# A change to a kernel

A Trainium2 kernel in raw Bass. Each change is traced through the code before it is run; then its result is given, and at the end why.

## The inputs

From the reference program:

~~~python
D_MODEL = 1024
BATCH = 1
SEQ = 1024
DEPTH = 2
DEC_BATCH = 8
DEC_SEQ = 16
PAST_LEN = 512
CHUNK = 64
QBLOCK = 128
EPS = 1e-6
NEG = -1e30
CONV_W = 256
CONV_K = 3
MLA_HEADS = 4
Q_LORA = 256
KV_LORA = 128
QK_NOPE = 128
QK_ROPE = 64
V_HEAD = 128
MLA_W = MLA_HEADS * V_HEAD
MLA_THETA = 10000.0
MLA_SCALE = (QK_NOPE + QK_ROPE) ** -0.5
SWA_HEADS = 4
SWA_KV_HEADS = 2
SWA_G = SWA_HEADS // SWA_KV_HEADS
SWA_HD = 64
SWA_W = SWA_HEADS * SWA_HD
WINDOW = 128
SWA_CACHE = WINDOW - CHUNK
SWA_THETA = 150000.0
D_MIX = CONV_W + MLA_W + SWA_W
IN_SIZES = (CONV_W, CONV_W, CONV_W, CONV_W,
            Q_LORA, KV_LORA, QK_ROPE, MLA_W,
            SWA_HEADS * SWA_HD, SWA_KV_HEADS * SWA_HD, SWA_KV_HEADS * SWA_HD, SWA_W)
D_IN = sum(IN_SIZES)
kernel_name = "hybrid_stream_conv_mla_swasink_step"
_drawn_inputs = setup_inputs
def setup_inputs(seed: int = 0) -> dict:
    key = jax.random.key(seed)
    ks = jax.random.split(key, 21)
    def nrm(k, shape, scale):
        return jax.random.normal(k, shape, jnp.float32) * scale
    return {
        "x_prompt": nrm(ks[0], (BATCH, SEQ, D_MODEL), 1.0),
        "x_sample": nrm(ks[1], (DEC_BATCH, DEC_SEQ, D_MODEL), 1.0),
        "c_prompt": nrm(ks[2], (BATCH, D_MODEL), 1.0),
        "c_sample": nrm(ks[3], (DEC_BATCH, D_MODEL), 1.0),
        "cache_conv": nrm(ks[4], (DEPTH, DEC_BATCH, CONV_K - 1, CONV_W), 1.0),
        "cache_mla_ckv": nrm(ks[5], (DEPTH, DEC_BATCH, PAST_LEN, KV_LORA), 1.0),
        "cache_mla_krope": nrm(ks[6], (DEPTH, DEC_BATCH, PAST_LEN, QK_ROPE), 1.0),
        "cache_swa_k": nrm(ks[7], (DEPTH, DEC_BATCH, SWA_CACHE, SWA_KV_HEADS, SWA_HD), 1.0),
        "cache_swa_v": nrm(ks[8], (DEPTH, DEC_BATCH, SWA_CACHE, SWA_KV_HEADS, SWA_HD), 1.0),
        "norm_g": 1.0 + nrm(ks[9], (DEPTH, D_MODEL), 0.05),
        "w_mod": nrm(ks[10], (DEPTH, D_MODEL, 3 * D_MODEL), D_MODEL ** -0.5),
        "b_mod": nrm(ks[11], (DEPTH, 3 * D_MODEL), 0.01),
        "w_in": nrm(ks[12], (DEPTH, D_MODEL, D_IN), D_MODEL ** -0.5),
        "conv_w": nrm(ks[13], (DEPTH, CONV_K, CONV_W), CONV_K ** -0.5),
        "q_norm_g": 1.0 + nrm(ks[14], (DEPTH, Q_LORA), 0.05),
        "kv_norm_g": 1.0 + nrm(ks[15], (DEPTH, KV_LORA), 0.05),
        "w_uq": nrm(ks[16], (DEPTH, Q_LORA, MLA_HEADS * (QK_NOPE + QK_ROPE)), Q_LORA ** -0.5),
        "w_ukv": nrm(ks[17], (DEPTH, KV_LORA, MLA_HEADS * (QK_NOPE + V_HEAD)), KV_LORA ** -0.5),
        "swa_sink": nrm(ks[18], (DEPTH, SWA_HEADS), 1.0),
        "w_out": nrm(ks[19], (DEPTH, D_MIX, D_MODEL), D_MIX ** -0.5),
        "final_norm_g": 1.0 + nrm(ks[20], (D_MODEL,), 0.05),
    }
def setup_inputs(seed=0):
    import zlib
    import numpy as np
    out = dict(_drawn_inputs(seed))
    spreads = {}
    factors = {'cache_mla_krope': 3.418, 'q_norm_g': 8.0, 'swa_sink': 8.0}
    for name, (base, spread) in spreads.items():
        noise = np.random.default_rng([zlib.crc32(name.encode()), seed]).standard_normal(out[name].shape)
        drawn = base * np.exp(spread * noise) if base else spread * noise
        out[name] = __import__('jax').numpy.asarray(drawn.astype(out[name].dtype))
    for name, factor in factors.items():
        out[name] = (out[name] * factor).astype(out[name].dtype)
    return out
~~~

## The kernel

This version passes the check below. Parts that the changes do not touch are left out, as marked.

~~~python
import numpy as np
import concourse.bass as bass
from concourse import mybir
F32 = mybir.dt.float32
F32R = mybir.dt.float32r
BF16 = mybir.dt.bfloat16
ACT = mybir.ActivationFunctionType
ALU = mybir.AluOpType
AX = mybir.AxisListType
P = 128
D = 1024
KD = D // P
DEPTH = 2
SEQ, NB, TS = 1024, 8, 16
NTOK = SEQ + NB * TS
TILES = NTOK // P
ST = TILES - 1
PAST = 512
BLK = 384
NBLK = NTOK // BLK
# ... lines 21 to 23 left out
HEADS = 4
# ... lines 25 to 31 left out
NIN, NOUT = 2 * len(PAIRS), KD
# ... lines 33 to 40 left out
def plan_loads(last):
# ... lines 42 to 53 left out
    for x, slot in zip(loads, slots):
        landed[slot] += 16 * {"out": 3, "again": 3}.get(x[0], 2 if x in (("in", CV_H), ("next", 0)) else 1)
        plan[x] = (slot, landed[slot])
    plan[("in", 0)], plan[("in", 1)] = (0, 0), (1, 0)
    return loads, plan, landed
# ... lines 59 to 67 stand in the diff
        nonlocal job, unit
        units = len(keys)
        groups.append(dict(kind=kind, idx=idx, jobs=list(range(job, job + jobs)), keys=keys,
# ... lines 71 to 80 stand in the diff
UNIT_OF = {n: g for g in GROUPS for n in g["units"]}
# ... lines 82 to 97 stand in the diff
    SLOT_FREE[_j] = GROUP_OF[_same[-1]]["units"][-1] if _same else None
def plan_steps():
    steps, done, row = [], {"exp": -1, "norm": -1, "turn": -1, "scores": -1}, None
    def put(what, i):
        steps.append((what, i))
        if what in done:
            done[what] = i
    def exps(upto):
        while done["exp"] < min(upto, done["scores"]):
            j = done["exp"] + 1
            if SLOT_FREE[j] is not None and SLOT_FREE[j] > done["turn"]:
                return
            put("exp", j)
# ... lines 111 to 178 stand in the diff
DVE_STEPS, ACT_STEPS = 196, 50
class Signal:
    def __init__(self, nc, name, per, first=0):
        self.sem, self.per, self.name, self.first = nc.alloc_semaphore(name), per, name, first
    def at(self, layer, k):
        return layer * self.per + k + self.first
class Lane:
    def __init__(self, eng, layer, own=None):
        self.eng, self.layer, self.own, self.count = eng, layer, own, {}
    def link(self, ins, sig=None):
        sig = sig or self.own
        ins.then_inc(sig.sem, 1)
        begun = sig.per - sig.first if self.layer == -1 else 0
        self.count[sig.name] = self.count.get(sig.name, begun) + 1
        self.eng.wait_ge(sig.sem, sig.at(self.layer, self.count[sig.name]))
def build(nc, io):
    H_AT, X_AT, G_AT, RAW_AT, SPL_AT, TAB_AT, ZT_AT, SM_AT = (
        0, 73728, 115200, 152064, 168448, 184832, 194048, 203424)
    base = -(-nc.sbuf_base // 32) * 32
    def at(name, off, shape, dt=F32):
        return nc.alloc_sbuf_tensor_at(name, shape, dt, offset=base + off)
# ... lines 200 to 204 left out
    cq = at("cq", X_AT, [P, 2, NTOK])
    ckvT = at("ckvT", X_AT + 9216, [P, NTOK])
    ckv = at("ckv", X_AT + 13824, [P, TILES, P])
    krT = at("krT", X_AT + 18432, [P, NTOK])
# ... lines 209 to 215 stand in the diff
    w_hi = [at(f"w_hi{s}", SPL_AT + 8192 * s, [P, KD, P], F32R) for s in range(2)]
    w_lo = [at(f"w_lo{s}", SPL_AT + 8192 * s + 4096, [P, KD, P], F32R) for s in range(2)]
    for s in range(4):
# ... lines 219 to 227 left out
    w_uv = at("w_uv", ZT_AT + 4608, [P, HEADS, P])
# ... lines 229 to 235 left out
    qas = at("qas", ZT_AT + 2048, [P, NB, 64])
# ... lines 237 to 241 left out
    probs_lo = at("probs_lo", H_AT, [P, 6, 1024])
    probs_hi = at("probs_hi", X_AT + 23040, [P, 2, 1024])
    qa = at("qa", H_AT + 24576, [P, HEADS, NTOK])
    qr = at("qr", H_AT + 43008, [P, 2, NTOK])
# ... lines 246 to 254 stand in the diff
    sv_half = [at("sv_half0", X_AT + 13824, [P, 4, P]), at("sv_half1", X_AT + 15872, [P, 3, P])]
    probs_p = [at(f"probs_p{i}", TAB_AT + 2048 * i, [P, HEADS, P]) for i in range(2)]
    pT_p = [at(f"pT_p{i}", TAB_AT + 4096 + 2048 * i, [P, 2, 2 * P]) for i in range(2)]
    small = [SM_AT]
# ... lines 259 to 268 left out
    mod = sm("mod", [P, 3, KD, 1 + NB])
# ... lines 270 to 282 left out
    qrs = sm("qrs", [P, PAIRS_S, 64])
# ... lines 284 to 299 left out
    psum = nc.alloc_psum_tensor("psum", [P, 8, 512], F32)
# ... lines 301 to 310 left out
    mlc_in = [sg(f"mla_cache_landed{b}", 16 * 3) for b in range(PAIRS_S)]
# ... lines 312 to 354 left out
    q_lo = sg("queries_lo_ready", ST - SPLIT_FROM)
# ... lines 356 to 359 left out
    qa_c = sg("q_latent_copied_by_scalar", HEADS * NBLK // 2)
    qa_v = sg("q_latent_copied_by_vector", HEADS * NBLK // 2)
    qas_ok = sg("q_latent_sample_ready", 2)
    qrs_ok = sg("q_rope_sample_ready", 1)
    score = sg("scores_ready", NJOBS)
    negmax = sg("negmax_ready", NJOBS)
    expd = sg("exp_ready", NJOBS)
    p_ok = sg("probs_ready", NJOBS)
    pt_T = sg("probs_turned", NUNITS)
    pt_c = [sg("probs_turned_copied_by_scalar", COPIER.count(0)), sg("probs_turned_copied_by_vector", COPIER.count(1))]
    pv = sg("values_weighted", NUNITS)
# ... lines 371 to 379 left out
    ol_c = sg("latent_out_copied", len(GROUPS))
    conv_ok = sg("convolution_gated", 1)
    uv_mm = sg("mla_out_summed", TILES)
    uv_ok = sg("mla_gated", TILES)
# ... lines 384 to 415 left out
    def tile(t):
        return slice(t * P, (t + 1) * P)
# ... lines 418 to 421 left out
    HALVES = (slice(0, 64), slice(64, 128))
# ... lines 423 to 440 left out
            return s, src, lambda w: w[:, :, :].rearrange("p k (a d) -> p k a d", a=2)
        return s, r[:, :, (c % 2) * P:(c % 2 + 1) * P], lambda w: w[:, :, :]
    def job_width(j):
# ... lines 444 to 453 stand in the diff
    local_t = psum[:, 6:8, 2 * P:4 * P]
    local_v = psum[:, 6, 2 * P:4 * P]
    with nc.Block() as block:
        @block.sync
        def _(sp):
            sp.dma_start(ident[:], io["c_ident"]).then_inc(s_const.sem, 16)
            sp.dma_start(masks_f[:], io["c_masks"]).then_inc(s_const.sem, 16)
            sp.dma_start(crow[0:1, :], io["c_prompt"]).then_inc(s_c.sem, 16)
            sp.dma_start(crow[1:1 + NB, :], io["c_sample"]).then_inc(s_c.sem, 16)
# ... lines 463 to 465 left out
            sp.dma_start(tok[:, ST, :], io["x_sample"].rearrange("b t d -> (b t) d")).then_inc(s_tok[2].sem, 16)
            def load_pair(layer, i, slot):
                c0, w = PAIRS[i]
                src = io["w_in"][layer].rearrange("(k p) n -> p k n", p=P)[:, :, c0:c0 + w]
                for ks in ((slice(4, 8), slice(0, 4)) if i == CV_H else (slice(0, KD),)):
                    sp.dma_start(raw[:, slot, ks, 0:w], src[:, ks]).then_inc(w_in[slot].sem, 16)
            def load_vectors(layer):
                sp.dma_start(vectors[:], io["vectors"][layer]).then_inc(vec_in.sem, 16)
            load_vectors(0)
            for half in range(2):
                src = io["w_mod"][0].rearrange("(k p) n -> p k n", p=P)
                for i in range(2):
                    for a in range(2):
                        at_ = D * a + 512 * half
# ... lines 480 to 482 left out
            sp.dma_start(tab[:], io["c_rope"][0]).then_inc(tab_in.sem, 16)
# ... lines 484 to 487 left out
            def layer(L, last):
                lane = Lane(sp, L)
                loads, plan, _ = plans[last]
                def free(x):
                    kind, i = x
                    if kind in ("in", "out", "again"):
                        sp.wait_ge(lo_w.sem, lo_w.at(lane.layer, 2 * i + {"in": 0, "out": NIN, "again": NIN + NOUT}[kind]))
                    elif kind == "uq":
                        sp.wait_ge(qr_mm.sem, qr_mm.at(lane.layer, 2 * NBLK))
# ... lines 497 to 502 left out
                def load(x):
                    kind, i = x
                    slot = plan[x][0]
                    before = [y for y in [("in", 0), ("in", 1)] + loads[:loads.index(x)] if plan[y][0] == slot][-1]
                    free(before)
                    sem = w_in[slot].sem
                    if kind in ("gate", "next"):
                        lm, col = (L, 2 * D + 256 * i) if kind == "gate" else (L + 1, 256 * i)
                        src = io["w_mod"][lm].rearrange("(k p) n -> p k n", p=P)[:, :, col:col + 256]
                        for ks in ((slice(4, 8), slice(0, 4)) if col == 0 else (slice(0, KD),)):
                            sp.dma_start(raw[:, slot, ks], src[:, ks]).then_inc(sem, 16)
# ... lines 514 to 517 left out
                    elif kind == "ukv":
                        sp.dma_start(w_qkT[:], io["w_qkT"][L]).then_inc(sem, 16)
                    elif kind == "uq":
                        sp.dma_start(w_uqr[:], io["w_uqr"][L]).then_inc(sem, 16)
                    else:
                        cols = slice(256 * i, 256 * i + 256)
                        src = io["w_out"][L, 0:768].rearrange("(k p) n -> p k n", p=P)[:, :, cols]
                        for kv in range(2):
                            src2 = io["w_out"][L, 768 + 128 * kv:896 + 128 * kv].rearrange(
                                "(g p) n -> p g n", g=2)[:, :, cols]
                            sp.dma_start(raw[HALVES[kv], slot, 6:8, :], src2).then_inc(sem, 16)
                        sp.dma_start(raw[:, slot, 0:6, :], src).then_inc(sem, 16)
                def rope_table(which, used):
# ... lines 531 to 545 stand in the diff
                        rope_table(1, 1)
                    elif x_ == ("in", CV_H):
                        sp.wait_ge(svt_c.sem, svt_c.at(lane.layer, 3))
                        for i, w in enumerate((4, 3)):
# ... lines 550 to 553 left out
                for i in range(2):
                    sp.dma_start(sv_s[i][0:CH], io["cache_swa_v"][L, i]).then_inc(sws_in.sem, 16)
                    for j in range(4):
                        b = 4 * i + j
                        sp.dma_start(sv_s[i][CH:OWN_KEYS, j, :], sv[TS * b:TS * b + TS, ST, :]).then_inc(sws_in.sem, 16)
                sp.wait_ge(score_p.sem, score_p.at(lane.layer, 6))
                sp.dma_start(sk_s[:], io["cache_swa_kT"][L]).then_inc(sws_in.sem, 16)
                load(("uq", 0))
                load(("ukv", 0))
                sp.wait_ge(lat_ok.sem, lat_ok.at(lane.layer, 2 * NBLK))
                sp.dma_start(io["mla_ckvT"][L], ckvT[:]).then_inc(outs.sem, 16)
                sp.dma_start(io["mla_kropeT"][L], krT[0:64, :]).then_inc(outs.sem, 16)
                sp.dma_start(io["swa_kT"][L], skT[:, SEQ - CH:NTOK]).then_inc(outs.sem, 16)
                sp.dma_start(io["swa_v"][L], sv[:, ST - 1:TILES, :]).then_inc(outs.sem, 16)
                sp.wait_ge(z_dve.sem, z_dve.at(lane.layer, 2 * CV_B + 1))
                sp.dma_start(io["conv_stateT"][L], state[:]).then_inc(outs.sem, 16)
                sp.wait_ge(pv_p.sem, pv_p.at(lane.layer, TILES))
                rope_table(0, 4)
                sp.wait_ge(conv_ok.sem, conv_ok.at(lane.layer, 1))
# ... lines 573 to 579 stand in the diff
                    todo.append((when[before], load, x_))
                for _, do, what in sorted(todo, key=lambda e: e[0]):
                    do(what)
# ... lines 583 to 589 left out
                if last:
                    sp.dma_start(fing[:], io["final_norm_g"].unsqueeze(0).broadcast_to([P, D])).then_inc(s_fing.sem, 16)
# ... lines 592 to 595 left out
                sp.dma_start(tab[:], io["c_rope"][0]).then_inc(tab_in.sem, 16)
# ... lines 597 to 620 left out
        def _(pool):
# ... lines 622 to 662 left out
        def _(pe):
# ... lines 664 to 748 left out
            def layer(L, last):
                lane = Lane(pe, L)
                plan = plans[last][1]
                def modulation(kind, i, sig):
                    s, count = plan[(kind, i)]
                    pe.wait_ge(w_in[s].sem, w_in[s].at(lane.layer, count))
# ... lines 755 to 766 left out
                def chunk(c, s):
                    pe.wait_ge(lo_w.sem, lo_w.at(lane.layer, c - 1))
                    pe.wait_ge(z_dve.sem, z_dve.at(lane.layer, c - 1))
                    products(s, [(n, 3 * s + n) for n in range(NBLK)], range(KD)).then_inc(z_done.sem, 1)
# ... lines 771 to 790 left out
                def first_out():
                    pe.wait_ge(lo_w.sem, lo_w.at(lane.layer, NIN))
                    pe.wait_ge(z_dve.sem, z_dve.at(lane.layer, NIN))
                    for n in range(2):
                        for half in range(2):
                            pe.wait_ge(lo_h.sem, lo_h.at(lane.layer, 2 + 2 * n + half + 1))
                            for s in range(2):
# ... lines 798 to 803 stand in the diff
                    s = k % 2
                    products(w_slot(NIN + k), [(n, 3 * s + n) for n in range(2)], range(KD)).then_inc(z_done.sem, 1)
                def out_b(j, spread=False):
                    k = ORDER_B[j]
                    c = NIN + k + (NOUT if j >= 6 else 0)
                    if j == 0:
                        pe.wait_ge(lo_h.sem, lo_h.at(lane.layer, 2 + 2 * NBLK))
# ... lines 811 to 853 left out
                def local_scores(t):
# ... lines 855 to 868 left out
                    for i in range(2 if t < ST else 0):
                        for a in range(2):
# ... lines 871 to 873 left out
                            for kv, half in enumerate(HALVES):
                                to = local_s[HALVES[a], kv, P * i:P * i + P]
# ... lines 876 to 890 left out
                def local_weigh(t):
# ... lines 892 to 894 left out
                    for b in range(NB if t == ST else 0):
                        i, j = divmod(b, 4)
                        for kv, half in enumerate(HALVES):
                            to = local_v[half, :].rearrange("p (g t) -> p g t", g=2)[:, :, TS * b:TS * b + TS]
# ... lines 899 to 917 left out
                def query_weights(k):
                    if k == 0:
                        s, count = plan[("ukv", 0)]
# ... lines 921 to 946 left out
                s_uq, count = plan[("uq", 0)]
                pe.wait_ge(w_in[s_uq].sem, w_in[s_uq].at(lane.layer, count))
# ... lines 949 to 977 left out
                def all_latent_queries():
                    for copied in (qa_c, qa_v):
                        pe.wait_ge(copied.sem, copied.at(lane.layer, HEADS * NBLK // 2))
                bank7 = [qa_v, HEADS * NBLK // 2]
                def free_bank7():
                    pe.wait_ge(bank7[0].sem, bank7[0].at(lane.layer, bank7[1]))
# ... lines 984 to 994 stand in the diff
                            half = HALVES[i % 2]
                            all_latent_queries()
                            pe.matmul(out[:, 0:w], qa[:, i, tile(t)], ckvT[:, 0:w], start=True, stop=False)
                            pe.matmul(out[:, 0:w], qr[half, i // 2, tile(t)], krT[half, 0:w], start=False, stop=False)
                        elif i == 0:
                            pe.wait_ge(key_lo.sem, key_lo.at(lane.layer, 2))
                            pe.wait_ge(q_st.sem, q_st.at(lane.layer, t - SPLIT_FROM + 1))
                        for a in range(0, w if t >= SPLIT_FROM else 0, 512):
                            b = min(a + 512, w)
                            for n, (q, k) in enumerate(((qa_hi[t % 2][:, i, :], ckv_hi), (qa_hi[t % 2][:, i, :], ckv_lo),
                                                        (qa_lo[t % 2][:, i, :], ckv_hi),
                                                        (qst[t % 2][:, i % 2, i // 2, :], kr_hi),
                                                        (qst[t % 2][:, i % 2, i // 2, :], kr_lo))):
                                pe.matmul(out[:, a:b], q, k[:, a:b], start=(n == 0), stop=(n == 4 and b < w))
                        mm = pe.matmul(out[:, w - CH:w], half_rows[0:1, :], band_mask[0:1, :],
                                       start=False, stop=True)
                    else:
                        pe.wait_ge(mlc_in[t].sem, mlc_in[t].at(lane.layer, 16 * 3))
# ... lines 1013 to 1022 stand in the diff
                                           block_mask, start=False, stop=True)
                    mm.then_inc(score.sem, 1)
                def turn_probs(n):
# ... lines 1026 to 1031 left out
                    if i == 0:
                        pe.wait_ge(p_ok.sem, p_ok.at(lane.layer, g["jobs"][-1] + 1))
# ... lines 1034 to 1036 left out
                            mm = pe.transpose(out[:, tile(k % 4)], probs(g["jobs"][0])[:, tile(k)], ident[:])
                    else:
                        for h in range(HEADS):
                            mm = pe.transpose(out[:, tile(h)], probs(g["jobs"][h])[:, tile(i)], ident[:])
                    mm.then_inc(pt_T.sem, 1)
                def weigh(n):
                    g = UNIT_OF[n]
                    i = g["units"].index(n)
                    gi = GROUPS.index(g)
                    last_one = i == len(g["units"]) - 1
                    if i == 0 and gi:
                        pe.wait_ge(ol_c.sem, ol_c.at(lane.layer, gi))
                    pe.wait_ge(pt_c[COPIER[n]].sem, pt_c[COPIER[n]].at(lane.layer, COPIES[n]))
                    if g["kind"] == "mla_s":
                        if i == 0:
                            mm = pe.matmul(psum[:, 6, 0:P], ckv[:, ST, :], pT[:, n % 3, 0:P], start=True, stop=False)
# ... lines 1053 to 1059 stand in the diff
                        mm = pe.matmul(psum[:, 6, :], ckv[:, g["keys"][i], :], pT[:, n % 3, :], start=(i == 0), stop=last_one)
# ... lines 1061 to 1073 stand in the diff
                rows = 0
                for what, i in STEPS:
                    if what == "scores":
# ... lines 1077 to 1100 left out
                for k in range(2, NOUT):
                    if k == 5:
                        pe.wait_ge(uv_ok.sem, uv_ok.at(lane.layer, TILES))
# ... lines 1104 to 1121 left out
        def _(act):
# ... lines 1123 to 1139 left out
            def modulate(lane, n, half):
                cols = slice(n * BLK, min(n * BLK + BLK, SEQ))
                ks = slice(4 * half, 4 * half + 4)
                act.wait_ge(scaled_x.sem, scaled_x.at(lane.layer, 3 + 2 * half + n if n < 2 else half + 1))
                for k in range(4 * half, 4 * half + 4):
                    ins = act.activation(h_hi[:, k, cols], scaled[:, k, cols], ACT.Identity, bias=mod[:, 0, k, 0:1])
                if n == NBLK - 1:
                    act.wait_ge(h_smp.sem, h_smp.at(lane.layer, half + 1))
                    ins = act.activation(h_hi[:, ks, SEQ:NTOK], scaled[:, ks, SEQ:NTOK], ACT.Copy)
# ... lines 1149 to 1157 left out
            for c in range(2):
                _, src, view = w_views(c, False)
# ... lines 1160 to 1168 left out
            def layer(L, last):
# ... lines 1170 to 1174 left out
                def rotate(src, pick, sig):
                    for i, (a, b) in enumerate(QUADS):
                        ins = act.activation(pick(rot[a:a + 32, :]), src[b:b + 32], ACT.Copy)
# ... lines 1178 to 1265 left out
                def exps(j):
                    s = slot_of(j)
                    act.wait_ge(negmax.sem, negmax.at(lane.layer, j + 1))
                    if SLOT_FREE[j] is not None:
                        act.wait_ge(pt_T.sem, pt_T.at(lane.layer, SLOT_FREE[j] + 1))
                    lane.link(act.activation(p_view(j), s_view(j), ACT.Exp, bias=nmax[:, s, 0:1], scale=MLA_SCALE,
                                             accum_out=psum_p[:, s, 0:1]), expd)
# ... lines 1273 to 1291 stand in the diff
                    lane.link(act.activation(ckv_hi[:], ckvT[:], ACT.Copy), key_hi)
# ... lines 1293 to 1299 stand in the diff
                    act.wait_ge(qa_v.sem, qa_v.at(lane.layer, HEADS * NBLK // 2))
                    lane.link(act.activation(qa_hi[t % 2][:], qa[:, :, tile(t)], ACT.Copy))
                    for a, half in enumerate(HALVES):
                        lane.link(act.activation(qst[t % 2][half, a], qr[half, :, tile(t)], ACT.Copy), q_hi if a else None)
                def stack_q(t):
                    act.wait_ge(q_lo.sem, q_lo.at(lane.layer, t - SPLIT_FROM + 1))
# ... lines 1306 to 1308 left out
                for what, i in STEPS:
# ... lines 1310 to 1317 left out
                    elif what == "copy" and COPIER[i] == 0:
                        act.wait_ge(pt_T.sem, pt_T.at(lane.layer, i + 1))
                        if i >= 3:
                            act.wait_ge(pv.sem, pv.at(lane.layer, i - 2))
# ... lines 1322 to 1335 stand in the diff
                act.wait_ge(lo_h.sem, lo_h.at(lane.layer, 2 + 2 * NBLK))
                for c in range(NIN + 2, NIN + 6):
                    split_w(c)
# ... lines 1339 to 1378 left out
        def _(dve):
# ... lines 1380 to 1382 left out
            dve.tensor_tensor(pick[:], ident[:, 0:1 + NB], ident[:, 32:33 + NB], ALU.add).then_inc(s_pick.sem, 1)
# ... lines 1384 to 1388 left out
            dve.scalar_tensor_tensor(csil[:], csil[:], 1.0, crow[:], ALU.add, ALU.mult).then_inc(s_cs.sem, 1)
# ... lines 1390 to 1430 left out
            def x_scale(lane, n, half):
                dve.wait_ge(bc_x.sem, bc_x.at(lane.layer, n + 2 if n < 2 else 1))
                cols = slice(n * BLK, min(n * BLK + BLK, SEQ))
                r = psum[:, 6 + n % 2, 0:BLK]
                ks = slice(4 * half, 4 * half + 4)
                for k in range(4 * half, 4 * half + 4):
                    ins = dve.scalar_tensor_tensor(scaled[:, k, cols], x[:, k, cols], amul[:, k, 0:1],
# ... lines 1438 to 1452 left out
            def lo_x(lane, n, half):
                ks = slice(4 * half, 4 * half + 4)
                cols = slice(n * BLK, min(n * BLK + BLK, SEQ))
                dve.wait_ge(hi_h.sem, hi_h.at(lane.layer, 9 + 2 * half + n if n < 2 else half + 1))
                for k in range(4 * half, 4 * half + 4):
                    ins = dve.scalar_tensor_tensor(h_lo[:, k, cols], scaled[:, k, cols], mod[:, 0, k, 0:1],
                                                   h_hi[:, k, cols].bitcast(F32), ALU.add, ALU.subtract)
                if n == NBLK - 1:
                    ins = dve.tensor_tensor(h_lo[:, ks, SEQ:NTOK], scaled[:, ks, SEQ:NTOK],
# ... lines 1462 to 1487 left out
            def layer(L, last):
# ... lines 1489 to 1492 left out
                cp = lambda *a, sig=None: lane.link(dve.tensor_copy(*a), sig)
                def split_w(c, load=None):
                    _, src, view = w_views(c, last, load)
# ... lines 1496 to 1534 left out
                for c in range(NIN):
# ... lines 1536 to 1567 left out
                    elif pair == CV_C:
                        up, us = u[:, j, 0:2 + SEQ], u[:, j, 2 + SEQ:].rearrange("p (b t) -> p b t", t=TS + 2)
# ... lines 1570 to 1628 left out
                for m in range(4):
                    latent_query(2 * m + 1)
# ... lines 1631 to 1647 stand in the diff
                    lane.link(dve.tensor_reduce(smax[:, s, 0:1], s_view(j), AX.X, ALU.max))
                    ts(nmax[:, s, 0:1], smax[:, s, 0:1], -MLA_SCALE, None, ALU.mult, sig=negmax)
                def normalise(j):
                    s = slot_of(j)
                    dve.wait_ge(expd.sem, expd.at(lane.layer, j + 1))
                    lane.link(dve.reciprocal(rinv[:, s, 0:1], psum_p[:, s, 0:1]))
                    ts(p_view(j), p_view(j), rinv[:, s, 0:1], None, ALU.mult, sig=p_ok)
                def gate_mla(t):
                    g = mix[:, 2:6, tile(t)]
                    stt(g, psum[:, 7, :].rearrange("p (h t) -> p h t", h=HEADS), 0.5, g, ALU.mult, ALU.mult, sig=uv_ok)
                n_uv = turned_rows = 0
                for what, i in STEPS:
# ... lines 1660 to 1663 left out
                    elif what == "split_q":
                        dve.wait_ge(q_hi.sem, q_hi.at(lane.layer, i - SPLIT_FROM + 1))
                        if i > SPLIT_FROM:
                            dve.wait_ge(q_st.sem, q_st.at(lane.layer, i - SPLIT_FROM))
                        tt(qa_lo[i % 2][:], qa[:, :, tile(i)], qa_hi[i % 2][:].bitcast(F32), ALU.subtract)
# ... lines 1669 to 1674 stand in the diff
                        normalise(i)
                    elif what == "split":
                        split_w(i)
                    elif what == "copy" and COPIER[i] == 1:
                        dve.wait_ge(pt_T.sem, pt_T.at(lane.layer, i + 1))
                        if i >= 3:
                            dve.wait_ge(pv.sem, pv.at(lane.layer, i - 2))
                        w = P if i == UNIT_OF[i]["units"][0] and UNIT_OF[i]["kind"] == "mla_s" else 512
                        cp(pT[:, i % 3, 0:w], psum[:, 5, 0:w], sig=pt_c[1])
# ... lines 1684 to 1690 stand in the diff
                        else:
                            dve.wait_ge(next_mm.sem, next_mm.at(lane.layer, i - N_GATE + 1))
                        cp(modrow[:], psum[:, 7, 0:256], sig=row_c)
                    elif what == "modT" and (i < N_GATE or not last):
# ... lines 1695 to 1697 left out
                        if i < N_GATE:
                            m = i
                            tt(mod[:, 2, 2 * m:2 * m + 2], sums,
                               spread(vec[:, V_BMOD + 16 + 2 * m:V_BMOD + 18 + 2 * m], 1 + NB), ALU.add, sig=gate_c)
                        else:
                            m = i - N_GATE
# ... lines 1704 to 1709 stand in the diff
                def residual_a(k):
                    dve.wait_ge(z_done.sem, z_done.at(lane.layer, NIN + k + 1))
# ... lines 1712 to 1788 left out
def constants():
    masks = np.zeros((NB, 3 * P + CH), np.float32)
    for b in range(NB):
        own = np.arange(P) // TS == b
# ... lines 1793 to 1807 left out
def kernel(**inputs):
# ... lines 1809 to 1811 left out
    arrays, io = {}, {}
# ... lines 1813 to 1833 left out
    for name, a in named.items():
        arrays[f"in_{name}"] = a
        io[name] = nc.dram_tensor(f"in_{name}", a.shape, mybir.dt.from_np(a.dtype), kind="ExternalInput").ap()
    for name, shape in _OUTS:
        io[name] = nc.dram_tensor(f"out_{name}", shape, F32, kind="ExternalOutput").ap()
# ... lines 1839 to 1849 left out
~~~

## The check

Each version is built for the chip and then run in the instruction-level simulator with its race detector on. The run must end, and the outputs must be finite and agree with the reference within bounds. A version can fail by a data race, a semaphore race, a deadlock, NaN or inf, wrong values, a read of memory that it has not written, or a refusal by the build. The simulator fills memory that was never written with NaN and refuses most reads of bytes that still belong to an earlier tile.

## Change 1, to the kernel above

~~~diff
--- before.py
+++ after.py
@@ -59,9 +59,12 @@
 V_G, V_BMOD, V_QG, V_KVG, V_CONV, V_ROWS = 0, 8, 32, 34, 35, 41
 V_SINK = V_ROWS + 2 * 2 * NB
 V_ALL = V_SINK + 2 * HEADS
-SLOTS = 8
+SLOTS = 9
 SPLIT_FROM = 3
 PAIRS_S = NB // 2
+ORDER = (("p", 2), ("p", 0), ("p", 1), ("p", 3), ("s", 0), ("p", 4), ("s", 1), ("p", 5), ("s", 2), ("p", 6), ("s", 3),
+         ("p", 7))
+P_ORDER = [i for kind, i in ORDER if kind == "p"]
 def plan_attention():
     groups, job, unit = [], 0, 0
     def add(kind, idx, jobs, keys):
@@ -71,10 +74,11 @@
                            units=list(range(unit, unit + units))))
         job += jobs
         unit += units
-    for t in range(ST):
-        add("mla_p", t, HEADS, list(range(t + 1)))
-    for b in range(PAIRS_S):
-        add("mla_s", b, 1, ["own", "past"])
+    for kind, i in ORDER:
+        if kind == "p":
+            add("mla_p", i, HEADS, list(range(i + 1)))
+        else:
+            add("mla_s", i, 1, ["own", "past"])
     return groups, job, unit
 GROUPS, NJOBS, NUNITS = plan_attention()
 GROUP_OF = {j: g for g in GROUPS for j in g["jobs"]}
@@ -82,16 +86,27 @@
 COPIER = [n % 2 for n in range(NUNITS)]
 COPIES = [COPIER[:n + 1].count(COPIER[n]) for n in range(NUNITS)]
 LAST = len(GROUPS) - 1
-MOD_AT = {(1, 1): 0, (2, 1): 1, (3, 1): 2, (3, 3): 3, (4, 1): 4, (4, 3): 5, (5, 1): 6, (5, 3): 7, (6, 1): 8,
-          (6, 4): 9, (7, 1): 10, (7, 4): 11}
+MOD_AT = {(0, 1): 0, (2, 1): 1, (3, 1): 2, (3, 3): 3, (5, 1): 4, (5, 3): 5, (7, 1): 6, (7, 3): 7, (7, 5): 8,
+          (9, 1): 9, (9, 3): 10, (9, 5): 11}
+INDEX = {key: gi for gi, key in enumerate(ORDER)}
+SPLIT_AT = {1: 3, 2: 4, INDEX["s", 0]: 5, INDEX["s", 1]: 6, INDEX["s", 2]: 7}
+NEXT_P = {gi: min((i for i in range(gi + 1, len(ORDER)) if ORDER[i][0] == "p"), default=None) for gi in range(len(ORDER))}
+UP_OF = [gi for gi, (kind, i) in enumerate(ORDER) if kind == "p" or i == PAIRS_S - 1]
 LOCAL_FROM = 2 * CV_H - 2
 OWN_KEYS = CH + TS
 def slot_of(j):
     g = GROUP_OF[j]
     i = g["jobs"].index(j)
     if g["kind"] == "mla_p":
-        return ((2, 3, 6, 7), (4, 5, 0, 1))[g["idx"] % 2][i]
-    return 2 + g["idx"] % 2
+        return ((2, 3, 6, 7), (4, 5, 0, 1))[side(g["idx"])][i]
+    return SLOTS - 1
+def side(t):
+    return P_ORDER.index(t) % 2
+def banks_of(j):
+    small = sum(HEADS for t in P_ORDER[:4])
+    return (j % 4,) if j < small else (2 * (j % 2), 2 * (j % 2) + 1)
+BANKS_FREE = {_j: max((_i for _i in range(_j) if set(banks_of(_i)) & set(banks_of(_j))), default=None)
+              for _j in range(NJOBS)}
 SLOT_FREE = {}
 for _j in range(NJOBS):
     _same = [i for i in range(_j) if slot_of(i) == slot_of(_j)]
@@ -111,68 +126,75 @@
     def norms(upto):
         while done["norm"] < min(upto, done["exp"]):
             put("norm", done["norm"] + 1)
+    def stack(t):
+        if ("stack_q", t) not in steps:
+            put("stack_q", t)
     def scores():
         g = GROUP_OF[done["scores"] + 1]
-        if g["kind"] == "mla_p" and g["idx"] >= SPLIT_FROM and g["jobs"][0] == done["scores"] + 1:
-            put("stack_q", g["idx"])
+        if g["kind"] == "mla_p" and g["idx"] >= SPLIT_FROM:
+            stack(g["idx"])
         put("scores", done["scores"] + 1)
         put("maxima", done["scores"])
-    scores()
-    scores()
-    while done["scores"] <= GROUPS[0]["jobs"][-1]:
-        exps(done["scores"] - 1)
+    def may_score():
+        j = done["scores"] + 1
+        return j < NJOBS and (BANKS_FREE[j] is None or BANKS_FREE[j] <= done["exp"])
+    def turn(n):
+        if done["turn"] < n:
+            put("turn", n)
+            put("copy", n)
+    for j in range(GROUPS[1]["jobs"][-1] + 1):
         scores()
-    exps(GROUPS[0]["jobs"][-1])
+        exps(j)
+        norms(j - 1)
     norms(GROUPS[0]["jobs"][-1])
     for gi, g in enumerate(GROUPS):
-        ahead = GROUPS[gi + 1]["jobs"][-1] + 1 if gi < LAST else NJOBS - 1
-        js = list(range(done["scores"] + 1, min(ahead, NJOBS - 1) + 1))
         units = g["units"]
-        at = [len(units) * i // len(js) for i in range(len(js))]
-        if gi == 1:
-            put("split_keys", 0)
-        if SPLIT_FROM <= gi + 2 < ST:
-            put("split_q", gi + 2)
+        to = NEXT_P[gi]
+        ahead = NJOBS - 1 if to in (None, LAST) else GROUPS[to]["jobs"][-1] + (ORDER[to + 1][0] == "p")
+        js = range(done["scores"] + 1, ahead + 1)
+        at = [max(len(units) - 1, 1) * i // len(js) for i in range(len(js))]
+        if gi in SPLIT_AT:
+            put("split_q", SPLIT_AT[gi])
+        if gi == 2:
+            put("samples", 0)
         for q, n in enumerate(units):
-            if q == 0:
-                for _ in range(at.count(0)):
-                    exps(done["scores"] - 1)
+            for _ in range(at.count(q)):
+                exps(done["scores"])
+                if may_score():
                     scores()
-                put("turn", n)
-                put("copy", n)
-                if gi and GROUPS[gi - 1]["kind"] == "mla_p":
-                    put("up", gi - 1)
-            else:
-                for _ in range(at.count(q)):
-                    if done["exp"] < done["scores"] - 1:
-                        exps(done["scores"] - 1)
-                    if done["exp"] >= done["scores"] - 1:
-                        scores()
-                if (gi, q) in MOD_AT:
-                    put("mod", MOD_AT[gi, q])
-                    row = MOD_AT[gi, q]
-            if q + 1 < len(units):
-                put("turn", n + 1)
-                put("copy", n + 1)
+            if (gi, q) in MOD_AT:
+                put("mod", MOD_AT[gi, q])
+                row = MOD_AT[gi, q]
+            turn(n)
+            if (gi, q) == (0, 1):
+                put("split_keys", 0)
+            if n < units[-1]:
+                turn(n + 1)
+            elif gi < LAST and done["exp"] >= GROUPS[gi + 1]["jobs"][-1]:
+                norms(GROUPS[gi + 1]["jobs"][-1])
+                turn(n + 1)
+            if q == 0 and gi - 1 in UP_OF:
+                put("up", gi - 1)
             put("weigh", n)
             if n == units[-1]:
                 put("out", gi)
+            if q == 0 and gi in SPLIT_AT:
+                stack(SPLIT_AT[gi])
             if row is not None and ((gi, q) not in MOD_AT or n == units[-1]):
                 put("modT", row)
                 row = None
             before = done["exp"]
             exps(done["scores"])
             norms(before)
-        while js and done["scores"] < js[-1]:
-            exps(done["scores"] - 1)
+            if gi == LAST and q in (3, 5):
+                put("split", NIN + q // 4)
+        while done["scores"] < ahead:
+            exps(done["scores"])
+            assert may_score()
             scores()
         if gi < LAST:
             exps(GROUPS[gi + 1]["jobs"][-1])
             norms(GROUPS[gi + 1]["jobs"][-1])
-        if gi == LAST - 1:
-            put("split", NIN)
-            put("split", NIN + 1)
-    put("up", LAST)
     return steps
 STEPS = plan_steps()
 N_STORES = 5
@@ -209,7 +231,7 @@
     sqT = at("sqT", X_AT + 23040, [P, 2, NTOK])
     skT = at("skT", X_AT + 32256, [P, NTOK])
     sv = at("sv", X_AT + 36864, [P, TILES, P])
-    ckv_c = [at(f"ckv_c{i}", a, [P, 2, 4, P]) for i, a in enumerate((X_AT, X_AT + 32256, H_AT + 24576, H_AT + 28672))]
+    ckv_c = [at(f"ckv_c{i}", a, [P, 2, 4, P]) for i, a in enumerate((X_AT, X_AT + 32256))]
     mix = at("mix", G_AT, [P, KD, NTOK])
     tok = at("tok", G_AT, [P, TILES, D])
     raw = at("raw", RAW_AT, [P, 2, KD, 256])
@@ -246,9 +268,11 @@
     pT = at("pT", H_AT + 52224, [P, 3, 512])
     oL = at("oL", H_AT + 58368, [P, 2, HEADS, P])
     ckvT_c = [at(f"ckvT_c{i}", a, [P, 2, 512])
-              for i, a in enumerate((H_AT + 62464, H_AT + 66560, H_AT + 32768, H_AT + 36864))]
+              for i, a in enumerate((H_AT + 62464, H_AT + 66560))]
     krT_c = [at(f"krT_c{i}", a, [P, 512])
-             for i, a in enumerate((X_AT + 4096, X_AT + 6144, H_AT + 43008, H_AT + 45056))]
+             for i, a in enumerate((X_AT + 4096, X_AT + 6144))]
+    probs_s = at("probs_s", SPL_AT + 12288, [P, 640])
+    oL_s = [at(f"oL_s{i}", a, [P, 2, P]) for i, a in enumerate((X_AT + 8192, X_AT + 31232))]
     sk_s = at("sk_s", X_AT + 32256, [P, NB, OWN_KEYS])
     sq_s = at("sq_s", X_AT + 17408, [P, NB, 2 * TS])
     sv_s = [at(f"sv_s{i}", a, [P, 4, P]) for i, a in enumerate((X_AT + 13824, X_AT + 36864))]
@@ -444,10 +468,11 @@
         g = GROUP_OF[j]
         return P * len(g["keys"]) if g["kind"] == "mla_p" else 640
     def s_view(j):
-        return psum[:, 2 * (j % 2):2 * (j % 2) + 2, :].rearrange("p a b -> p (a b)")[:, 0:job_width(j)]
+        b = banks_of(j)
+        return psum[:, b[0]:b[-1] + 1, :].rearrange("p a b -> p (a b)")[:, 0:job_width(j)]
     def probs(j):
         s = slot_of(j)
-        return probs_lo[:, s, :] if s < 6 else probs_hi[:, s - 6, :]
+        return probs_lo[:, s, :] if s < 6 else probs_hi[:, s - 6, :] if s < 8 else probs_s
     def p_view(j):
         return probs(j)[:, 0:job_width(j)]
     local_s = psum[:, 6:8, 0:2 * P]
@@ -531,15 +556,16 @@
                     sp.wait_ge(roped.sem, roped.at(lane.layer, used))
                     sp.dma_start(tab[:], io["c_rope"][which]).then_inc(tab_in.sem, 16)
                 def cache(b):
+                    s = b % 2
                     if b == 0:
                         sp.wait_ge(qa_mm.sem, qa_mm.at(lane.layer, HEADS * NBLK))
                     elif b == 1:
                         sp.wait_ge(outs.sem, outs.at(lane.layer, 16 * N_STORES))
                     else:
-                        sp.wait_ge(q_lo.sem, q_lo.at(lane.layer, ST - SPLIT_FROM))
-                    sp.dma_start(ckvT_c[b][:], io["cache_mla_ckvT"][L, b]).then_inc(mlc_in[b].sem, 16)
-                    sp.dma_start(krT_c[b][:], io["cache_mla_kropeT"][L, b]).then_inc(mlc_in[b].sem, 16)
-                    sp.dma_start(ckv_c[b][:], io["cache_mla_ckv"][L, b]).then_inc(mlc_in[b].sem, 16)
+                        sp.wait_ge(pv.sem, pv.at(lane.layer, GROUPS[INDEX["s", b - 2]]["units"][-1] + 1))
+                    sp.dma_start(ckvT_c[s][:], io["cache_mla_ckvT"][L, b]).then_inc(mlc_in[b].sem, 16)
+                    sp.dma_start(krT_c[s][:], io["cache_mla_kropeT"][L, b]).then_inc(mlc_in[b].sem, 16)
+                    sp.dma_start(ckv_c[s][:], io["cache_mla_ckv"][L, b]).then_inc(mlc_in[b].sem, 16)
                 for x_ in loads[:len(PAIRS) - 2]:
                     load(x_)
                     if x_ == ("in", S_Q):
@@ -573,7 +599,7 @@
                 sp.dma_start(w_uv[:], io["w_uv"][L]).then_inc(w_uv_in.sem, 16)
                 when = {("gate", r) if r < N_GATE else ("next", r - N_GATE): gi + q / 16 for (gi, q), r in MOD_AT.items()}
                 when.update({("uq", 0): -2, ("ukv", 0): -3})
-                todo = [(at_, cache, b) for b, at_ in enumerate((-1, -0.9, ST - 2.7, ST - 2.7))]
+                todo = [(at_, cache, b) for b, at_ in enumerate((-1, -0.9, INDEX["s", 0] + 0.9, INDEX["s", 1] + 0.9))]
                 for x_ in [x for x in loads if x[0] in ("gate", "next") or x in (("out", 0), ("out", 1))]:
                     slot = plan[x_][0]
                     before = [y for y in loads[:loads.index(x_)] if plan[y][0] == slot][-1]
@@ -798,6 +824,8 @@
                                 mm = products(s, [(n, 3 * s + n)], HALF_K[half])
                                 if n == 1 and half == 1:
                                     mm.then_inc(z_done.sem, 1)
+                                if n == half == s == 0:
+                                    up_values(LAST)
                 def out_a(k):
                     pe.wait_ge(lo_w.sem, lo_w.at(lane.layer, NIN + k - 1))
                     pe.wait_ge(z_dve.sem, z_dve.at(lane.layer, NIN + k - 1))
@@ -984,11 +1012,12 @@
                 def scores(j):
                     g = GROUP_OF[j]
                     t, i = g["idx"], g["jobs"].index(j)
-                    if j >= 2:
-                        pe.wait_ge(expd.sem, expd.at(lane.layer, j - 1))
+                    if BANKS_FREE[j] is not None:
+                        pe.wait_ge(expd.sem, expd.at(lane.layer, BANKS_FREE[j] + 1))
                     else:
                         pe.wait_ge(roped.sem, roped.at(lane.layer, 4 + 2 * NBLK))
-                    out = psum[:, 2 * (j % 2):2 * (j % 2) + 2, :].rearrange("p a b -> p (a b)")
+                    b0 = banks_of(j)
+                    out = psum[:, b0[0]:b0[-1] + 1, :].rearrange("p a b -> p (a b)")
                     if g["kind"] == "mla_p":
                         w = (t + 1) * P
                         if t < SPLIT_FROM:
@@ -1013,10 +1042,10 @@
                         pe.wait_ge(qas_ok.sem, qas_ok.at(lane.layer, 2))
                         for a, e in ((0, 512), (512, 640)):
                             for s, half in enumerate(HALVES):
-                                keys = ckvT_c[t][:, s, :] if a == 0 else ckvT[:, SEQ:NTOK]
+                                keys = ckvT_c[t % 2][:, s, :] if a == 0 else ckvT[:, SEQ:NTOK]
                                 pe.matmul(out[half, a:e], qas[:, 2 * t + s, :], keys, start=True, stop=False)
                             for s, half in enumerate(HALVES):
-                                keys = krT_c[t][half, :] if a == 0 else krT[half, SEQ:NTOK]
+                                keys = krT_c[t % 2][half, :] if a == 0 else krT[half, SEQ:NTOK]
                                 mm = pe.matmul(out[half, a:e], qrs[half, t, :], keys, start=False, stop=(a == 0))
                         for s, half in enumerate(HALVES):
                             mm = pe.matmul(out[half, 512:640], own8[:, TS * (2 * t + s):TS * (2 * t + s) + 1].broadcast_to([NB, 64]),
@@ -1053,7 +1082,7 @@
                         else:
                             for r in range(2):
                                 for k in range(4):
-                                    mm = pe.matmul(psum[:, 6, 64 * r:64 * r + 64], ckv_c[g["idx"]][:, r, k, :],
+                                    mm = pe.matmul(psum[:, 6, 64 * r:64 * r + 64], ckv_c[g["idx"] % 2][:, r, k, :],
                                                    pT[:, n % 3, P * k + 64 * r:P * k + 64 * r + 64],
                                                    start=False, stop=(r == 1 and k == 3))
                     else:
@@ -1061,13 +1090,14 @@
                     mm.then_inc(pv.sem, 1)
                 mla_done = [0]
                 def up_values(gi):
-                    slot = GROUPS[gi]["idx"] % 2 if GROUPS[gi]["kind"] == "mla_p" else 0
+                    g = GROUPS[gi]
                     if mla_done[0] == 0:
                         pe.wait_ge(w_uv_in.sem, w_uv_in.at(lane.layer, 16))
                     pe.wait_ge(ol_c.sem, ol_c.at(lane.layer, gi + 1))
                     free_bank7()
                     for h in range(HEADS):
-                        mm = pe.matmul(psum[:, 7, tile(h)], w_uv[:, h, :], oL[:, slot, h, :], start=True, stop=True)
+                        o = oL[:, side(g["idx"]), h, :] if g["kind"] == "mla_p" else oL_s[h // 2][:, h % 2, :]
+                        mm = pe.matmul(psum[:, 7, tile(h)], w_uv[:, h, :], o, start=True, stop=True)
                     mm.then_inc(uv_mm.sem, 1)
                     mla_done[0] += 1
                     bank7[:] = [uv_ok, mla_done[0]]
@@ -1273,19 +1303,18 @@
                 def out(g):
                     act.wait_ge(pv.sem, pv.at(lane.layer, g["units"][-1] + 1))
                     if g["kind"] == "mla_p":
-                        if g["idx"] >= 2:
-                            act.wait_ge(uv_mm.sem, uv_mm.at(lane.layer, g["idx"] - 1))
-                        lane.link(act.activation(oL[:, g["idx"] % 2], psum[:, 6, :].rearrange("p (h t) -> p h t", h=HEADS),
+                        at_ = P_ORDER.index(g["idx"])
+                        if at_ >= 2:
+                            act.wait_ge(uv_mm.sem, uv_mm.at(lane.layer, at_ - 1))
+                        lane.link(act.activation(oL[:, at_ % 2], psum[:, 6, :].rearrange("p (h t) -> p h t", h=HEADS),
                                                  ACT.Copy), ol_c)
                     else:
-                        if g["idx"] == 0:
-                            act.wait_ge(uv_mm.sem, uv_mm.at(lane.layer, ST - 1))
-                        for s in range(2):
-                            b = 2 * g["idx"] + s
+                        cols = slice(2 * TS * g["idx"], 2 * TS * (g["idx"] + 1))
+                        for j in range(2):
                             lane.link(act.activation(
-                                oL[:, 0].rearrange("p (j a) t -> p a j t", a=2)[:, :, :, TS * b:TS * b + TS],
-                                psum[:, 6, 64 * s:64 * s + 64].rearrange("p (a j t) -> p a j t", a=2, j=2), ACT.Copy),
-                                ol_c if s else None)
+                                oL_s[j][:, :, cols].rearrange("p a (s t) -> p a s t", s=2),
+                                psum[:, 6, 0:P].rearrange("p (s a j t) -> p j a s t", s=2, a=2, j=2)[:, j], ACT.Copy),
+                                ol_c if j else None)
                 def split_keys():
                     act.wait_ge(roped.sem, roped.at(lane.layer, 4 + 2 * NBLK))
                     act.wait_ge(qa_mm.sem, qa_mm.at(lane.layer, HEADS * NBLK))
@@ -1293,7 +1322,7 @@
                     lane.link(act.activation(kr_hi[:], krT[:], ACT.Copy), key_hi)
                 def split_q(t):
                     if t - 2 >= SPLIT_FROM:
-                        act.wait_ge(score.sem, score.at(lane.layer, GROUPS[t - 2]["jobs"][-1] + 1))
+                        act.wait_ge(score.sem, score.at(lane.layer, GROUPS[INDEX["p", t - 2]]["jobs"][-1] + 1))
                     elif t % 2 == 1:
                         act.wait_ge(pv_p.sem, pv_p.at(lane.layer, TILES))
                         act.wait_ge(outs.sem, outs.at(lane.layer, 16 * N_STORES))
@@ -1322,14 +1351,17 @@
                         w = P if i == UNIT_OF[i]["units"][0] and UNIT_OF[i]["kind"] == "mla_s" else 512
                         lane.link(act.activation(pT[:, i % 3, 0:w], psum[:, 4 + i % 2, 0:w], ACT.Copy), pt_c[0])
                     elif what == "split":
+                        act.wait_ge(score.sem, score.at(lane.layer, NJOBS))
                         split_w(i)
                     elif what == "out":
                         out(GROUPS[i])
-                act.wait_ge(uv_mm.sem, uv_mm.at(lane.layer, TILES))
+                act.wait_ge(pt_T.sem, pt_T.at(lane.layer, NUNITS))
                 act.wait_ge(outs.sem, outs.at(lane.layer, 16 * N_STORES))
-                act.wait_ge(uv_ok.sem, uv_ok.at(lane.layer, TILES))
+                act.wait_ge(uv_ok.sem, uv_ok.at(lane.layer, TILES - 1))
                 act.wait_ge(qrs_ok.sem, qrs_ok.at(lane.layer, 1))
                 for n in range(NBLK):
+                    if n == NBLK - 1:
+                        act.wait_ge(uv_ok.sem, uv_ok.at(lane.layer, TILES))
                     for half in range(2):
                         ks = slice(4 * half, 4 * half + 4)
                         lane.link(act.activation(h_hi[:, ks, blk(n)], mix[:, ks, blk(n)], ACT.Copy), hi_h)
@@ -1631,17 +1663,18 @@
                     rope_query(2 + m)
                 for m in range(4, 6):
                     latent_query(2 * m + 1)
-                for s, half in enumerate(HALVES):
+                def sample_queries():
+                    for s, half in enumerate(HALVES):
+                        for a in range(2):
+                            ins = dve.tensor_copy(
+                                qrs[half, :, 32 * a:32 * a + 32].rearrange("p b (j t) -> p b j t", j=2),
+                                qr[HALVES[a], :, SEQ:NTOK].rearrange("p j (b s t) -> p s b j t", s=2, t=TS)[:, s])
+                            lane.link(ins, qrs_ok if s and a else None)
+                    dve.wait_ge(qa_c.sem, qa_c.at(lane.layer, HEADS * NBLK // 2))
                     for a in range(2):
-                        ins = dve.tensor_copy(
-                            qrs[half, :, 32 * a:32 * a + 32].rearrange("p b (j t) -> p b j t", j=2),
-                            qr[HALVES[a], :, SEQ:NTOK].rearrange("p j (b s t) -> p s b j t", s=2, t=TS)[:, s])
-                        lane.link(ins, qrs_ok if s and a else None)
-                dve.wait_ge(qa_c.sem, qa_c.at(lane.layer, HEADS * NBLK // 2))
-                for a in range(2):
-                    cp(qas[:, :, 32 * a:32 * a + 32].rearrange("p b (j t) -> p b j t", j=2),
-                       qa[:].rearrange("p (j a) t -> p a j t", a=2)[:, a, :, SEQ:NTOK]
-                       .rearrange("p j (b t) -> p b j t", t=TS), sig=qas_ok)
+                        cp(qas[:, :, 32 * a:32 * a + 32].rearrange("p b (j t) -> p b j t", j=2),
+                           qa[:].rearrange("p (j a) t -> p a j t", a=2)[:, a, :, SEQ:NTOK]
+                           .rearrange("p j (b t) -> p b j t", t=TS), sig=qas_ok)
                 def maxima(j):
                     s = slot_of(j)
                     dve.wait_ge(score.sem, score.at(lane.layer, j + 1))
@@ -1669,6 +1702,8 @@
                         for a, half in enumerate(HALVES):
                             tt(qr_lo[half], qr[half, :, tile(i)], qst[i % 2][half, a].bitcast(F32), ALU.subtract,
                                sig=q_lo if a else None)
+                    elif what == "samples":
+                        sample_queries()
                     elif what == "maxima":
                         maxima(i)
                     elif what == "norm":
@@ -1684,7 +1719,7 @@
                     elif what == "up":
                         n_uv += 1
                         dve.wait_ge(uv_mm.sem, uv_mm.at(lane.layer, n_uv))
-                        gate_mla(n_uv - 1)
+                        gate_mla(GROUPS[i]["idx"] if GROUPS[i]["kind"] == "mla_p" else ST)
                     elif what == "mod" and (i < N_GATE or not last):
                         if i < N_GATE:
                             dve.wait_ge(gate_mm.sem, gate_mm.at(lane.layer, i + 1))
@@ -1704,6 +1739,9 @@
                             cp(mod[:, m // 4, 2 * (m % 4):2 * (m % 4) + 2], sums, sig=next_c)
                 for n in range(NBLK):
                     for half in range(2):
+                        if n == 0 and half == 1:
+                            dve.wait_ge(uv_mm.sem, uv_mm.at(lane.layer, TILES))
+                            gate_mla(P_ORDER[-1])
                         lo(lane, n, half, mix, 2 + 2 * n + half + 1)
                 for c in range(NIN + 2, NIN + 6):
                     split_w(c)
~~~

### Trace

1. Hunks in order.
- `SLOTS` 8→9; `ORDER`, `P_ORDER` added; groups interleave prompt and sample jobs.
- `MOD_AT`, `SPLIT_AT`, `NEXT_P`, `UP_OF`, `slot_of`, `side`, `banks_of`, `BANKS_FREE`: slots, score banks, step positions.
- `plan_steps` rewritten: scores, exps, norms, turns, ups, splits, "samples".
- `ckv_c`, `ckvT_c`, `krT_c` go from four buffers to two; `probs_s` (SPL) and `oL_s` (X) are new.
- `s_view`, `probs`: new banks and slot 8.
- `cache(b)`: buffer b%2, waits `pv`; `todo` times change.
- `first_out` gains `up_values(LAST)`; PE `scores`, `weigh`, `up_values` re-indexed.
- ACT `out`, `split_q`, "split", tail waits.
- DVE `sample_queries`, "up", and a last `gate_mla` in the `lo` loop.

2. Groups by hand, as gi: kind, units, jobs.
- 0: p2, 0-2, 0-3. 1: p0, 3, 4-7. 2: p1, 4-5, 8-11. 3: p3, 6-9, 12-15.
- 4: s0, 10-11, 16. 5: p4, 12-16, 17-20. 6: s1, 17-18, 21. 7: p5, 19-24, 22-25.
- 8: s2, 25-26, 26. 9: p6, 27-33, 27-30. 10: s3, 34-35, 31. 11: p7, 36-43, 32-35.

That gives 36 jobs and 44 units, as many as before, so `score`, `pv` and the others keep their counts.

3. Can a single bank be too small? `small` is 16, so jobs 0-15 take bank j%4; the widest is p3 at 512 fp32, one 2 KiB bank, the Trainium skill's limit for one matmul output. Job 16 on use pairs. `BANKS_FREE`: jobs 4-15 → j-4, 16 → 13, 17 → 15, then j-2. Job 16 waits for `expd` 14, which covers jobs 12 and 13 in banks 0 and 1. `maxima` precedes exp through `negmax`, so no reader remains. For p3 the loop over `a` runs once with stop False and the mask matmul closes the group.

4. Banks 1 and 3 are now written by jobs 1 and 3, with no wait for an exp. Each of p2's scores runs `all_latent_queries()` ahead of its matmul and also waits on `roped`, so query copies and rope reads are finished. Which banks the earlier phases use is in left-out lines.

5. Does `assert may_score()` trip, or a step wait on a later one? First loop: job j scored, exp j, norm j-1, up to exp 7.
- gi 0: ahead 8; score 8 at q 0. exp 8 needs `SLOT_FREE` 2 and returns while turn is 1; at q 1 turn 2 is placed and exp 8 follows. At q 2, turn 3.
- gi 1: ahead 12, at = [0,0,0,0]; scores 9-12, exps 8-11, `stack_q` 3 after `split_q` 3; turn 4, then exp 12 once unit 3 is turned.
- gi 2: scores 13-15. gi 3: ahead 20, at = [0,0,1,1,2]; 16 needs exp 13, 18 needs exp 16, placed by then.
- gi 5: 21-25, where exp 21 needs turn 11, done in gi 4. gi 7: 26-30. gi 9: 31-35.

All jobs from 8 on are scored inside the unit loops, so the final `while` bodies and the assert never run. `at` with empty `js` divides nothing.

6. Turn n+1 ahead of weigh n: copy i waits `pv` i-2, that is weigh i-3. Turn 3 comes after weigh 1 and copy 3 needs only weigh 0. Turn 36 likewise. The p_ok wait of each first turn has its norms placed just before it.

7. Split of queries: steps 3,4,5,6,7 at gi 1,2,4,6,8, each followed by its stack in that group, so DVE's `q_st` wait is met. ACT for t=5 waits `score` 16, t=6 waits 21, t=7 waits 26; all those scores are placed earlier. `split_keys` at (0,1) precedes score 12, the first `key_lo` reader.

8. Are sample queries ready? "samples" is at gi 2; score 16 is in gi 3 and waits `qas_ok` 2. `qrs` is written earlier on DVE with `link` waits, so `qas_ok` implies it. qa and qr are still intact, since caches no longer overlay them.

9. Two cache buffers. `cache(2)` waits `pv` 12, weigh 11 of s0; PE's score 16 read the same buffers earlier in its order. `cache(3)` waits 19. SP order: rows 4 and 5 load at keys 3.06 and 3.19, before 4.9; rows 6 and 7 at 5.06 and 5.19, before 6.9; row 8 (at (7,5)) loads at 7.06 after cache 3, which needs only gi 6. No cycle appears. Every reader uses `t % 2` or `["idx"] % 2`.

10. Space of new tensors. `oL_s` spans X+8192..9216 and 31232..32256. `krT_c1` ends at 8192, `ckvT` starts at 9216, `probs_hi` ends at 31232, `ckv_c1` starts at 32256. `cq` and `sqT` lie below, dead: ACT waited `qa_mm` and, at `split_q(3)`, `pv_p`. `probs_s` is SPL+12288..14848, inside `w_lo[1]`. Other aliases of SPL sit in left-out lines.

11. Does the split of NIN+1 overwrite `probs_s` early? It is at gi 11, q 5, after units 34 and 35 were turned; ACT's copies of later units waited on a larger `pt_T`, and ACT waits `score` NJOBS. On the other side, the last NIN chunk's products are long consumed.

12. `out` for samples: psum column 64s+32a+16j+t goes to `oL_s[j][:, a, 32·idx+16s+t]`; up reads `oL_s[h // 2][:, h % 2, :]`, so h = 2j+a, the removed lines' mapping. Three free dimensions, ACT reading PSUM: legal. Each sample group has one `ol_c` and one own link, so `ACT_STEPS` holds; the DVE links only move, so `DVE_STEPS` holds.

13. Ups: `UP_OF` = 0,1,2,3,5,7,9,10,11, nine = TILES. Steps place eight; `first_out` issues the ninth. `oL` reuse: position at_ waits `uv_mm` at_-1; p7 (7) waits 6, which is p5's up, the reader of that side. DVE gates idx or ST in the same order.

14. Is the tail a cycle? ACT writes `h_hi` n=0 after `uv_ok` 8; DVE `lo(0,0)` gives `lo_h` 3; PE multiplies banks 0, then `up_values(11)`; DVE waits `uv_mm` 9 and gates tile 7; ACT's n=2 waits `uv_ok` 9. No step needs a later one. Tile 7 is columns 896-1023, only in n=2.

15. Overlay in the tail. `h_hi` covers probs_lo and part of qa: `pt_T` 44 orders those. The region past 36864 should be `h_lo`, though its declaration is left out: then lo(0,0), k=3, ends at 50688+1536 = 52224, where pT begins. Half 1, k=4 and 5, reaches pT and oL (59904..61440), but stands after the `uv_mm` TILES wait, which follows weigh 43 and the last oL read. That placement fits to the byte.

16. `nmax` and its neighbours at slot 8: their shapes are left out and presumably follow `SLOTS`; growth is tiny. `maxima` 21 rewrites slot 8 after norm 16 on the same engine.

17. Weighing: nothing found fails. The riskiest access is the `lo` write over pT and oL beside the ninth up, closed by `dve.wait_ge(uv_mm.sem, uv_mm.at(lane.layer, TILES))`. Remaining doubt is SPL aliasing of `probs_s` and the early banks 1 and 3, which would be a race. The forecast is a pass.

Verdict before the run: it passes the check (chance of passing: 77 in 100).

### Result

The version passed the check. It also gave the right result on a Trainium2 chip.

## Why change 1 passed

A near version deadlocked:

~~~text
DeadlockException: Deadlock detected!
simulate(): machine quiescent with 49 timeline(s) still parked — deadlock:
  core 0 I-2549: parked on SemWait { wait: SyncWait { sync_type: semaphore, id: 161, ant_name: Some("q_latent_sample_ready"), wait_mode: sem_ge_imm, wait_value: Some(2), wait_reg: None }, receive_overhead_ns: 29 }
  core 0 I-267: parked on SemWait { wait: SyncWait { sync_type: semaphore, id: 123, ant_name: Some("gate_summed"), wait_mode: sem_ge_imm, wait_value: Some(2), wait_reg: None }, receive_overhead_ns: 0 }
[cut]
~~~

From that version to this one:

~~~diff
--- before.py
+++ after.py
@@ -90,5 +90,6 @@
           (9, 1): 9, (9, 3): 10, (9, 5): 11}
 INDEX = {key: gi for gi, key in enumerate(ORDER)}
-SPLIT_AT = {INDEX["p", t] - 2: t for t in range(SPLIT_FROM, ST)}
+SPLIT_AT = {1: 3, 2: 4, INDEX["s", 0]: 5, INDEX["s", 1]: 6, INDEX["s", 2]: 7}
+NEXT_P = {gi: min((i for i in range(gi + 1, len(ORDER)) if ORDER[i][0] == "p"), default=None) for gi in range(len(ORDER))}
 UP_OF = [gi for gi, (kind, i) in enumerate(ORDER) if kind == "p" or i == PAIRS_S - 1]
 LOCAL_FROM = 2 * CV_H - 2
@@ -149,9 +150,12 @@
     for gi, g in enumerate(GROUPS):
         units = g["units"]
-        ahead = min(GROUPS[gi + 1]["jobs"][-1] + 1 if gi < LAST else NJOBS, NJOBS - 1)
+        to = NEXT_P[gi]
+        ahead = NJOBS - 1 if to in (None, LAST) else GROUPS[to]["jobs"][-1] + (ORDER[to + 1][0] == "p")
         js = range(done["scores"] + 1, ahead + 1)
         at = [max(len(units) - 1, 1) * i // len(js) for i in range(len(js))]
         if gi in SPLIT_AT:
             put("split_q", SPLIT_AT[gi])
+        if gi == 2:
+            put("samples", 0)
         for q, n in enumerate(units):
             for _ in range(at.count(q)):
@@ -165,6 +169,4 @@
             if (gi, q) == (0, 1):
                 put("split_keys", 0)
-            if gi == 2 and q == 0:
-                put("samples", 0)
             if n < units[-1]:
                 turn(n + 1)
~~~

The easiest place to break is the first sample score, job 16. On PE it waits `qas_ok.at(lane.layer, 2)`, which only DVE's "samples" step raises. PE, ACT and DVE each follow `STEPS` in list order, so "samples" must precede any DVE step that needs job 16. That rule comes from the code.

In the near version, gi 2 had `ahead` = 15 + 1 = 16, so jobs 13 to 16 were all placed at q 0. `put("samples", 0)` came after that loop. DVE would then meet `maxima` 16, waiting for `score` 17, before `sample_queries`, while PE waited for its result: a cycle of two. The message fits: I-2549 is parked on `q_latent_sample_ready` at 2. DVE's own wait is not in the printed part; the step order makes it the partner, since DVE cannot reach "samples" without passing `maxima` 16. The wait on `gate_summed` at 2 is likely downstream, since modulation row 1 at (2, 1) follows job 16 in PE's list.

Two edits each separate the pair. `put("samples", 0)` now stands before gi 2's unit loop. `(ORDER[to + 1][0] == "p")` adds nothing at gi 2, because `ORDER[4]` is a sample, so job 16 moves to gi 3. Either edit without the other was not run.

The trace in hindsight. The forecast was right. Step 8 decided it: "samples" at gi 2, score 16 in gi 3, `qas_ok` 2 between them. Step 5 supplied the placement; recounted, gi 2 scores 13 to 15 and gi 3 scores 16 to 20.

One detail of step 5 is false: it lists exp 8 again under gi 1, but exp 8 is placed in gi 0 at q 1, as the line before it says, so gi 1 places exps 9 to 12. Nothing else in the trace depends on it.

Steps 4, 10 and 11 left earlier bank use and SPL aliases to unprinted lines. Step 15 assumed where `h_lo` lies, step 16 guessed the shapes of `nmax` and its neighbours, and step 9's row order rests on an unprinted slot plan. The passing check reported no race or bad read in those places, and the chip run gave the right result.

To carry over. When jobs are reordered across one shared step list, find each newly early job's operand producer, and check that its step precedes, on the producing engine, every step that waits for that job.
